# A change to a kernel

A Trainium2 kernel in raw Bass. Each change is traced through the code before it is run; then its result is given, and at the end why.

## The inputs

From the reference program:

~~~python
D_MODEL = 2048
BATCH = 1
SEQ = 256
DEPTH = 1
N_MEM = 256
BRANCH_W = 1024
N_BRANCH = 3
CHUNK = 128
SG_GROUPS = 8
SG_GROUP_W = BRANCH_W // SG_GROUPS
SSM_GROUP_W = 16
SSM_GROUPS = BRANCH_W // SSM_GROUP_W
SSM_STATE = 64
XA_HEADS = 4
XA_HEAD_DIM = BRANCH_W // XA_HEADS
N_IN = 7 * BRANCH_W + N_BRANCH * D_MODEL
EPS = 1e-6
DT_MIN = 1e-3
DT_MAX = 1e-1
EIG_CLIP = 1e-4
N_MIXERS = 2
GRID_W = 64
N_HEADS = 16
HEAD_DIM = D_MODEL // N_HEADS
WIN_H_MAX = 8
WIN_W = 16
CONV_WIDTH = 31
D_FF = 4 * D_MODEL
N_CONV_LAYERS = (DEPTH + N_MIXERS - 1) // N_MIXERS
N_NA_LAYERS = DEPTH // N_MIXERS
NORM_EPS = 1e-5
_drawn_inputs = setup_inputs
def setup_inputs(seed=0):
    out = dict(first_inputs(seed))
    for name, value in second_inputs(seed + 1).items():
        if name != "x":
            out[name + "_2"] = value
    return out
def setup_inputs(seed=0):
    import zlib
    import numpy as np
    out = dict(_drawn_inputs(seed))
    spreads = {}
    factors = {'mem_norm_g': 8.0,
     'sg_ln_g': 18.998,
     'sg_ln_b': 64.0,
     'ssm_a_re': 64.0,
     'ssm_a_im': 27.88,
     'ssm_log_dt': 28.112,
     'ssm_b_re': 38.296,
     'ssm_b_im': 38.296,
     'ssm_c_re': 37.992,
     'ssm_c_im': 38.536,
     'glu_w': 16.614,
     'glu_b': 64.0,
     'norm_mix_g_2': 6.061,
     'norm_ffn_g_2': 3.997,
     'final_norm_g_2': 7.809,
     'conv_b_pw1_2': 6.134,
     'conv_b_dw_2': 10.161,
     'conv_ln_g_2': 5.571,
     'conv_ln_b_2': 6.591,
     'conv_b_pw2_2': 4.078,
     'sg_b': 3.342}
    for name, (base, spread) in spreads.items():
        noise = np.random.default_rng([zlib.crc32(name.encode()), seed]).standard_normal(out[name].shape)
        drawn = base * np.exp(spread * noise) if base else spread * noise
        out[name] = __import__('jax').numpy.asarray(drawn.astype(out[name].dtype))
    for name, factor in factors.items():
        out[name] = (out[name] * factor).astype(out[name].dtype)
    return out
~~~

## The kernel

This version passes the check below. Parts that the changes do not touch are left out, as marked.

~~~python
import math
from contextlib import ExitStack
import numpy as np
import concourse.bass as bass
from concourse import mybir
F32 = mybir.dt.float32
F32R = mybir.dt.float32r
I32 = mybir.dt.int32
ALU = mybir.AluOpType
ACT = mybir.ActivationFunctionType
AX = mybir.AxisListType.X
T = 256
RAW, WN = 7, 4
CH = 1024
# ... lines 15 to 25 left out
        self.stage, self.t, self.kind, self.name, self.idx, self.nch = stage, t, kind, name, idx, nch
        self.banks, self.before, self.members = [], [], ()
        self.end = self.half = self.comb = self.evac = self.col = self.grp = 0
        self.tells = False
NEAR_S5 = ("au", "ag", "g0", "b0", "xg")
def plan():
# ... lines 32 to 58 left out
    def together(stage, name, members, per, kpc):
        nonlocal b
        lead = Job(stage, 0, "G", name, 0, 16 // kpc)
        lead.members, lead.kpc = members, kpc
# ... lines 63 to 89 left out
        for bk in banks:
# ... lines 91 to 149 left out
        for i, at in enumerate((6, 9, 12, 15, 15, 15)):
# ... lines 151 to 153 left out
    for t in range(4, 16):
        one("p2", t, "W", "w_p2", t, 2)
    for q in range(4):
        if q == 0:
            group(*[Job("up", t, "W", "w_up", t, 2) for t in range(4)])
        for t in range(0 if q else 4, 16):
            one("up", 16 * q + t, "W", "w_up", 16 * q + t, 2)
# ... lines 161 to 166 left out
NC = len(STEP)
ENDED = {}
for _j in JOBS:
    if _j.kind != "G":
# ... lines 171 to 173 left out
    return AT[stage, t].end
def first(stage, t=0):
    return next(c for c in range(NC) if STEP[c][0] is AT[stage, t])
P1, P1_END = first("p1g"), end("cv", 15)
# ... lines 178 to 184 stand in the diff
    LOW_V[_c] = LOW_V.get(_c - 1, 0) + (_c not in ON_POOL and _c not in PLAIN)
    LOW_G[_c] = LOW_G.get(_c - 1, 0) + (_c in ON_POOL)
RX = 10
X_N = (11, 12, 13, 14, 15, 16, 18, 20, 22, 24)
# ... lines 189 to 201 left out
    def wait_ge(self, sem, v):
        if self.seen.get(id(sem), 0) < v:
            self.e.wait_ge(sem, v)
            self.seen[id(sem)] = v
    def own(self):
        self.n += 1
        return 1
class HiLo:
    def __init__(self, both, n):
        self.hi, self.lo = both[:, 0:n, :], both[:, n:2 * n, :]
        self.both = both.rearrange("p (h n) t -> p h n t", h=2)
def taps_plan():
    lanes, nxt, done, have, at, n_done = {}, 0, set(), 0, {}, 0
# ... lines 215 to 256 left out
COPIES = [(r, g) for r in range(4) for g in range(4)]
# ... lines 258 to 261 left out
LN2 = P1_END
# ... lines 263 to 267 left out
def _build(nc, a, out, ctx):
# ... lines 269 to 272 left out
    def at(name, off, n, dt=F32):
        return nc.alloc_sbuf_tensor_at(name, [128, n], dt, offset=base + off)[:, :]
# ... lines 275 to 286 left out
    wh = at("wh", o_wh, WN * CH, F32R).rearrange("p (s n) -> p s n", s=WN)
# ... lines 288 to 293 left out
    Xf = tiles("Xf", o_X, 16)
    Mf = tiles("Mf", o_M, 16)
    cst = at("cst", o_C, NCONST)
    o = o_C + NCONST * 4
    ones = at("ones", o, 128)
# ... lines 299 to 302 left out
    o_scr = o
# ... lines 304 to 320 left out
    by_cos, by_sin = [[pair2(f"turned_{name}{i}", at_k)
                       for i, at_k in enumerate([o_YB + (12 + k) * K1] + [o_YX + (e + k) * K1 for e in early] +
# ... lines 323 to 327 left out
    KT = tiles("KT", o_X + 8 * K1, 8)
# ... lines 329 to 331 left out
    F0 = tiles("F0", o_F, 16)
    upad = [at(f"upad{i}", o_F + 28 * K1 + i * 1152, 286) for i in range(4)]
    F1 = tiles("F1", o_YB, 16)
    fold = [tiles(f"fold{i}", o_F + (8 + 4 * i) * K1, 4) for i in range(2)]
    wide = [at(f"wide{i}", o_F + i * 1152, 288) for i in range(6)]
    shifted = [at(f"shifted{i}", o_YA + i * 4 * 284 * 4, 4 * 284).rearrange("p (g x) -> p g x", g=4) for i in range(6)]
    xt = at("xt", o_M, 4096).rearrange("p (h n) -> p h n", h=2)
    finB = at("finB", o_YB, 2048)
    unseen = [at(f"unseen{h}", o_F + (20 + 2 * h) * K1, 512) for h in range(2)]
    extra = [at(f"extra{i}", o_F + (33 + i) * K1, T) for i in range(2)]
# ... lines 342 to 347 stand in the diff
    gate_x = [at(f"gate_x{g}", o_X + 4 * g * K1 if g < 3 else o_scr, 1024).rearrange("p (h n) -> p h n", h=2)
              for g in range(4)]
    gate_b = [at(f"gate_b{g}", o_YX + 4 * g * K1, 1024).rearrange("p (h n) -> p h n", h=2) for g in range(4)]
    hp0 = HiLo(Yr[:, 0:32, :], 16)
# ... lines 352 to 358 left out
    h1 = HiLo(Hr, 16)
# ... lines 360 to 366 left out
    st = small[:, 32:64]
    rs_x, rs_mem = st[:, 0:2], st[:, 2:4]
    mA = keep[0]
    rows_sq = st[:, 18:26].rearrange("p (h g) -> p h g", h=2)
    rows_part, rows_r = st[:, 26:28], st[:, 28:30]
    def cv(name, i=0):
        off = C_OFF[name][0] + i
        return cst[:, off:off + 1]
# ... lines 375 to 382 left out
    def row(ap):
        return ap.rearrange("p (o t) -> p o t", o=1)
# ... lines 385 to 389 left out
    s_v, s_a, s_p = sem("s_v"), sem("s_a"), sem("s_p")
# ... lines 391 to 414 left out
    s_psq, s_f0, s_fsq, s_xsq = sem("s_psq"), sem("s_f0"), sem("s_fsq"), sem("s_xsq")
    s_psum, s_fsum, s_xfp, s_xsum = sem("s_psum"), sem("s_fsum"), sem("s_xfp"), sem("s_xsum")
    s_mx, s_h1h, s_h1l = sem("s_mx"), sem("s_h1h"), sem("s_h1l")
    s_grp, s_unit, s_dg, s_wide, s_xf15 = sem("s_grp"), sem("s_unit"), sem("s_dg"), sem("s_wide"), sem("s_xf15")
    s_wdw, s_hb, s_pad, s_conv = sem("s_wdw"), sem("s_hb"), sem("s_pad"), sem("s_conv")
    s_zero, s_fold = sem("s_zero"), sem("s_fold")
    s_away = sem("s_away")
    s_shift = [sem(f"s_shift{i}") for i in range(3)]
    s_piv, s_mA, s_ctr, s_lsq, s_lnm = sem("s_piv"), sem("s_mA"), sem("s_ctr"), sem("s_lsq"), sem("s_lnm")
    s_lneps, s_lnroot, s_lns, s_lsil, s_cph, s_cpl = (sem("s_lneps"), sem("s_lnroot"), sem("s_lns"), sem("s_lsil"),
                                                      sem("s_cph"), sem("s_cpl"))
# ... lines 426 to 439 left out
    def of(j):
        return bank[j.banks[0]][:, j.col:j.col + T]
    def slot(t):
        return bank[4 + t % 2][:, 0:T]
# ... lines 444 to 448 left out
    def sync(e):
# ... lines 450 to 473 left out
        for c in range(1, NC + 1):
# ... lines 475 to 480 left out
            if c in (1, 3, 5, 7):
                i = c // 2
                e.dma_start(Mf[:, 4 * i:4 * i + 4, :], a["memT"][:, 4 * i:4 * i + 4, :]).then_inc(s_mem[i], 16)
# ... lines 484 to 491 left out
            if c >= OUT - 10 and (c - OUT + 10) % 4 == 0 and c < OUT + 6:
# ... lines 493 to 497 left out
                e.dma_start(Xf[:, 4 * i:4 * i + 4, :], a["xT"][:, 4 * i:4 * i + 4, :]).then_inc(s_xa[i], 16)
            if c == FFN + 8:
                w.wait_ge(s_lnm, 1)
# ... lines 501 to 508 left out
    def gpsimd(e):
        w = Waits(e)
        def low(c):
            if c not in ON_POOL:
                return
# ... lines 514 to 519 stand in the diff
                            ALU.subtract).then_inc(s_low_g, 1)
        def tables(n):
            k = n // 4 * 4 + Q_ORDER[n % 4]
            cs = wcs[n % 2]
            d, p = (x.rearrange("p r (a b) -> p r a b", a=16) for x in (cs, wpt))
            def sides(r, j):
                return (tab[:, 0, r, k, :][:, :, None].broadcast_to((128, 16, 16)),
                        tab[:, 1, j, k, :][:, None, :].broadcast_to((128, 16, 16)))
# ... lines 528 to 537 left out
            e.tensor_tensor(cs[:, 0, :], cs[:, 0, :], wpt[:, 1, :], ALU.subtract)
# ... lines 539 to 543 left out
        for c in range(1, NC):
# ... lines 545 to 553 left out
            if c == P1 + 10:
                w.wait_ge(s_mx, 16)
                for i in range(6):
                    e.memset(wide[i], 0.0).then_inc(s_zero, 1)
# ... lines 558 to 561 left out
    def scalar(e):
# ... lines 563 to 588 left out
        def evac(j):
# ... lines 590 to 626 left out
            elif j.stage in ("g2", "g1"):
# ... lines 628 to 632 left out
                for h in range(2):
                    e.activation(gate[:, h, :], bank[j.banks[h]], ACT.Tanh, scale=0.5).then_inc(s_evac, 1)
# ... lines 635 to 653 left out
            elif j.stage == "out":
# ... lines 655 to 659 left out
                if t >= 2:
                    w.wait_ge(s_f0, t - 1)
                half(j, kept(j))
            elif j.stage == "a":
# ... lines 664 to 667 left out
                e.activation(kept(j), of(j), ACT.Identity, bias=cv("bpw1", t)).then_inc(s_evac, 1)
            elif j.stage == "gt":
                done(w, j)
                w.wait_ge(s_hb, 1)
                if t >= 4:
                    w.wait_ge(s_pad, t - 3)
# ... lines 674 to 682 stand in the diff
                e.activation(Mf[:, t, :], bank[j.banks[0]][:, 0:T], ACT.Identity, scale=0.5,
                             bias=cv("bdw", t)).then_inc(s_evac, 1)
            elif j.stage == "p2":
                if t == 0:
                    e.preload_act_table(ACT.Sqrt)
                w.wait_ge(s_comb, j.comb)
                e.activation(h2.hi[:, t, :], Xf[:, t, :], ACT.Copy, scale=cv("ffn", t)).then_inc(s_h2h, 1)
                if t >= 8:
                    w.wait_ge(s_fqs, t - 7)
                e.activation(scrB[t % 8], Xf[:, t, :], ACT.Square).then_inc(s_fq, 1)
            elif j.stage == "up":
# ... lines 694 to 701 left out
                e.activation(hid.hi[:, t % 16, :], kept(j), ACT.Copy).then_inc(s_hidh, 1)
# ... lines 703 to 796 left out
        def copied(t, pairs):
            i = ON_PE.index(t)
            w.wait_ge(s_pad, t + 1)
            for r, g in pairs:
                e.activation(shifted[i][32 * r:32 * r + 32, g, :], wide[i][32 * g:32 * g + 32, r:r + 284],
                             ACT.Copy).then_inc(s_shift[i % 3], 4)
# ... lines 803 to 806 left out
        def norm_conv():
            conv_squares(6)
            high(LN2 + 2)
            w.wait_ge(s_lneps, 1)
            e.activation(st[:, 10:12], st[:, 10:12], ACT.Sqrt).then_inc(s_lnroot, 1)
            e.preload_act_table(ACT.Silu)
            high(LN2 + 3)
            for n, (t0, nt) in enumerate(NORMED):
                val = bank[4 + n % 2][:, 0:nt * T].rearrange("p (n t) -> p n t", n=nt)
                w.wait_ge(s_lns, n + 1)
                if n >= 2:
                    w.wait_ge(s_cpl, n - 1)
                for t in range(t0, t0 + nt):
                    e.activation(val[:, t - t0, :], Mf[:, t, :], ACT.Silu, scale=cv("lng", t),
                                 bias=cv("lnb", t)).then_inc(s_lsil, 1)
                w.wait_ge(s_lsil, t0 + nt)
                e.activation(cp.hi[:, t0:t0 + nt, :], val, ACT.Copy).then_inc(s_cph, 1)
                if n >= 3:
                    high(LN2 + 1 + n)
# ... lines 826 to 928 left out
    def vector(e):
        w = Waits(e)
        def low(c):
            if c in ON_POOL or c in PLAIN:
                return
            w.wait_ge(s_hi, HIGH[c])
            e.tensor_tensor(wl[:, c % RAW, :], raw[:, c % RAW, :], wh[:, c % WN, :].bitcast(F32),
                            ALU.subtract).then_inc(s_low_v, 1)
# ... lines 937 to 977 left out
        def gated(j, n, other, pair, scale=None):
# ... lines 979 to 988 left out
        def evac(j):
            t, bk = j.t, bank[j.banks[0]]
# ... lines 991 to 1030 left out
            elif j.stage == "glu":
                add_half(j, kept(j))
                w.wait_ge(s_comb, j.comb)
                e.tensor_scalar(kept(j), kept(j), cv("glub", t), 0.5, ALU.add, ALU.mult).then_inc(s_glb, 1)
# ... lines 1035 to 1043 left out
            elif j.stage == "gt":
                if t == 0:
                    e.tensor_scalar(hb, cvs("bpw1")[:, 16:32], 0.5, None, ALU.mult).then_inc(s_hb, 1)
                taps(("before", j.end))
                if t < 15:
                    w.wait_ge(s_evac, j.evac)
                if t in ON_PE:
                    w.wait_ge(s_zero, ON_PE.index(t) + 1)
                    pad = wide[ON_PE.index(t)]
# ... lines 1053 to 1059 left out
                if t == 15:
                    taps("rest")
                    centre(2)
                    centre(3)
# ... lines 1064 to 1069 stand in the diff
                if t == 14:
# ... lines 1071 to 1088 stand in the diff
                                       ALU.add).then_inc(s_v, w.own())
                w.wait_ge(s_v, w.n)
                e.tensor_tensor(Xf[:, t, :], Xf[:, t, :], bk[:, T:2 * T], ALU.add).then_inc(s_comb, 1)
                w.wait_ge(s_h2h, t + 1)
                w.wait_ge(s_comb, j.comb)
                e.scalar_tensor_tensor(h2.lo[:, t, :], Xf[:, t, :], cv("ffn", t), h2.hi[:, t, :].bitcast(F32), ALU.mult,
                                       ALU.subtract).then_inc(s_h2l, 1)
# ... lines 1096 to 1101 left out
            elif j.stage == "up":
# ... lines 1103 to 1111 left out
                e.tensor_tensor(hid.lo[:, t % 16, :], s, hid.hi[:, t % 16, :].bitcast(F32),
                                ALU.subtract).then_inc(s_hidl, 1)
            elif j.stage == "dn":
# ... lines 1115 to 1121 left out
                for h in range(2):
                    x = xt[:, h, g * 512:g * 512 + 512]
                    e.tensor_tensor(x, x, bank[j.banks[h]], ALU.add).then_inc(s_evac, 1)
# ... lines 1125 to 1362 left out
        def spatial(c):
            i, part = divmod(c - Z, Z_STEP)
            if part == 1:
# ... lines 1366 to 1368 left out
                for g in (2 * i, 2 * i + 1):
                    o = 256 * (g % 2)
                    ins = e.scalar_tensor_tensor(zb[:, g, :].rearrange("p (c t) -> p c t", c=2),
# ... lines 1372 to 1396 left out
        def out_second(t):
            w.wait_ge(s_xa[t // 4], 16)
            w.wait_ge(s_f0, t + 1)
            if t >= 1:
                w.wait_ge(s_xfp, t)
            e.tensor_tensor(scrB[6], Xf[:, t, :], F0[:, t, :], ALU.mult).then_inc(s_v, w.own())
# ... lines 1403 to 1413 left out
        def across(v, n, s_done):
            e.tensor_tensor(dg[:, n:n + 2, :], ident[:, None, :].broadcast_to((128, 2, 128)),
                            v[:, :, None].broadcast_to((128, 2, 128)), ALU.mult).then_inc(s_done, 1)
        def post(c):
            j = AT["out", 15]
            p, ff, xf, xx = (bank[7][:, 2 * i:2 * i + 2] for i in range(4))
            r, a, r2 = st[:, 0:2], st[:, 2:4], st[:, 4:6]
# ... lines 1421 to 1423 left out
            e.scalar_tensor_tensor(Mf[:, 0, :], kept(j), cv("post", 15), Xf[:, 15, :], ALU.mult,
# ... lines 1425 to 1433 left out
            across(r, 0, s_dg)
            w.wait_ge(s_v, w.n)
            e.scalar_tensor_tensor(a, xf, 2.0, a, ALU.mult, ALU.add).then_inc(s_v, w.own())
            w.wait_ge(s_v, w.n)
            e.tensor_tensor(a, a, r, ALU.mult).then_inc(s_v, w.own())
            w.wait_ge(s_v, w.n)
# ... lines 1440 to 1473 stand in the diff
        def taps(c):
            for lane, d, j in TAPS.get(c, ()):
                t = ON_DVE[d]
                ac, pad = bank[4 + lane][:, 0:T], upad[d % 4]
                wj = cst[:, C_OFF["wdw"][0] + t * 31 + j:C_OFF["wdw"][0] + t * 31 + j + 1]
                if j == 0:
# ... lines 1480 to 1483 left out
                    e.tensor_scalar(ac, pad[:, 0:T], wj, cv("bdw", t), ALU.mult, ALU.add).then_inc(s_v, w.own())
                    lane_at[lane] = w.n
                else:
# ... lines 1487 to 1490 left out
                    else:
                        w.wait_ge(s_h1l, t + 1)
                        e.scalar_tensor_tensor(Mf[:, t, :], pad[:, j:j + T], wj, ac, ALU.mult,
                                               ALU.add).then_inc(s_conv, 1)
        def fold_early():
            w.wait_ge(s_ctr, 2)
            w.wait_ge(s_mx, 16)
            e.tensor_tensor(fold[0], Mf[:, 0:4, :], Mf[:, 4:8, :], ALU.add).then_inc(s_fold, 1)
            w.wait_ge(s_lsq, 2)
            e.tensor_tensor(fold[1], F1[:, 0:4, :], F1[:, 4:8, :], ALU.add).then_inc(s_fold, 1)
        def fold_to_one(i, src, n):
            f = fold[i]
            e.tensor_tensor(f[:, 0:2, :], f[:, 0:2, :], f[:, 2:4, :], ALU.add).then_inc(s_fold, 1)
            w.wait_ge(s_fold, n + 1)
            e.tensor_tensor(f[:, 0, :], f[:, 0, :], f[:, 1, :], ALU.add).then_inc(s_fold, 1)
# ... lines 1506 to 1511 stand in the diff
            w.wait_ge(s_mA, 1)
            if t0 >= 13:
                j = AT["cv", t0]
                w.wait_ge(s_mm, j.end)
                w.wait_ge(s_h1l, 16)
                w.wait_ge(s_v, w.n)
                e.scalar_tensor_tensor(Mf[:, t0, :], bank[j.banks[0]][:, 0:T], 0.5, pivot[t0 - 13], ALU.mult,
                                       ALU.subtract).then_inc(s_ctr, 1)
                return
# ... lines 1521 to 1546 stand in the diff
                w.wait_ge(s_wide, 3)
                w.wait_ge(s_ctr, 7)
                w.wait_ge(s_lsq, 7)
                e.tensor_tensor(f, f, row(bank[6][:, 0:T]).broadcast_to((128, nt, T)),
                                ALU.mult).then_inc(s_v, w.own())
            def low_part(n):
                t0, nt = NORMED[n]
                w.wait_ge(s_cph, n + 1)
                e.tensor_tensor(cp.lo[:, t0:t0 + nt, :],
                                bank[4 + n % 2][:, 0:nt * T].rearrange("p (n t) -> p n t", n=nt),
                                cp.hi[:, t0:t0 + nt, :].bitcast(F32), ALU.subtract).then_inc(s_cpl, 1)
            times(0)
            for n, (t0, nt) in enumerate(NORMED):
                f = Mf[:, t0:t0 + nt, :]
                w.wait_ge(s_v, w.n)
                w.wait_ge(s_wide, 4)
                e.tensor_tensor(f, f, row(bank[7][:, T:2 * T]).broadcast_to((128, nt, T)),
                                ALU.subtract).then_inc(s_lns, 1)
                if n + 1 < len(NORMED):
                    times(n + 1)
                if n >= 1:
                    low_part(n - 1)
            low_part(len(NORMED) - 1)
        e.memset(ones, 1.0 / 2048).then_inc(s_ones, 1)
        for i in range(4):
            for t in range(4 * i, 4 * i + 4):
                w.wait_ge(s_x0h, t + 1)
                e.scalar_tensor_tensor(hp0.lo[:, t, :], Xf[:, t, :], cv("pre", t), hp0.hi[:, t, :].bitcast(F32),
                                       ALU.mult, ALU.subtract).then_inc(s_x0l, 1)
# ... lines 1576 to 1579 left out
        for c in range(1, NC + 1):
# ... lines 1581 to 1638 left out
            if g is not None:
                for n in (2 * g, 2 * g + 1):
                    w.wait_ge(s_mgh, n + 1)
                    w.wait_ge(s_mt, n + 1)
                    e.scalar_tensor_tensor(mgp.lo[:, 2 * n:2 * n + 2, :], Mf[:, 2 * n:2 * n + 2, :], 0.5,
                                           mgp.hi[:, 2 * n:2 * n + 2, :].bitcast(F32), ALU.mult,
                                           ALU.subtract).then_inc(s_mgl, 1)
# ... lines 1646 to 1660 left out
            if P1 <= c <= P1_END:
                taps(c)
            if c in (PIVOT + 1, NEXT):
                centre(0 if c == PIVOT + 1 else 1)
            if c == NEXT:
                for t in (13, 14, 15):
# ... lines 1667 to 1677 stand in the diff
                rstd(5, keep[1], 1e-5)
    def tensor(e):
        w = Waits(e)
        ACTS = {"bx": (hp0, s_x0l, 1, 0), "q": (hp0, s_x0l, 1, 0), "av": (hp, s_hl, 2, 0), "k": (mp, s_ml, 2, 0),
# ... lines 1682 to 1684 left out
                "out": (mgp, s_mgl, 2, 0), "p1g": (h1, s_h1l, 1, 0), "a": (h1, s_h1l, 1, 0), "gt": (h1, s_h1l, 1, 0), "p2g": (cp, s_cpl, 0, 0),
                "p2": (cp, s_cpl, 0, 0),
                "up": (h2, s_h2l, 1, 0), "dn": (hid, s_hidl, 1, 0)}
        def low_there(c):
            if c in ON_POOL:
# ... lines 1690 to 1692 left out
        def ready(per, k):
            return k // per + 1 if per else NORMED_FOR[k]
        def chunk(c):
            j, i = STEP[c]
            pair, s_act, per, n0 = ACTS.get(j.stage, (None,) * 4)
            n0 = j.t // 4 * 16 if j.stage == "dn" else n0
            if i == 0:
                if j.stage == "b2":
                    w.wait_ge(s_o, 8)
                for before in j.before:
# ... lines 1703 to 1706 left out
                    elif before is not None:
                        w.wait_ge(s_ctr, before.t - 8)
# ... lines 1709 to 1712 left out
            first_part, last_part = i == 0, i == j.nch - 1
            if j.kind != "W":
                low_there(c)
            if j.kind == "G":
                ins = chunk_for_all(j, i, s, r, pair, s_act, per)
            elif j.kind == "M":
                for kk in range(2):
# ... lines 1720 to 1723 left out
                    for h in range(2):
                        xh = pair.hi[:, k, h * 128:h * 128 + 128]
                        xl = pair.lo[:, k, h * 128:h * 128 + 128]
                        dst = bank[j.banks[h]]
                        e.matmul(dst, xh, rh, start=first_part and kk == 0, stop=False)
                        e.matmul(dst, xh, rl, start=False, stop=False)
                        ins = e.matmul(dst, xl, rh, start=False, stop=last_part and kk == 1)
            elif j.kind == "W":
                dst = bank[j.banks[0]]
                w.wait_ge(s_hi, HIGH[c])
                for kk in range(8):
                    k = 8 * i + kk
                    w.wait_ge(s_act, n0 + ready(per, k))
                    e.matmul(dst.rearrange("p (h t) -> p h t", h=2), wh[:, s, kk * 128:kk * 128 + 128],
                             pair.both[:, :, k, :], start=first_part and kk == 0, stop=last_part and kk == 7,
                             skip_group_check=True)
                low_there(c)
                for kk in range(8):
                    ins = e.matmul(dst[:, 0:T], wl[:, r, kk * 128:kk * 128 + 128], pair.hi[:, 8 * i + kk, :],
                                   start=False, stop=last_part and kk == 7, skip_group_check=True)
            else:
                dst = bank[j.banks[0]]
                for kk in range(8):
                    k = 8 * i + kk
                    w.wait_ge(s_act, n0 + ready(per, k))
                    lh = wh[:, s, kk * 128:kk * 128 + 128]
                    ll = wl[:, r, kk * 128:kk * 128 + 128]
                    e.matmul(dst[:, 0:T], lh, pair.hi[:, k, :], start=first_part and kk == 0, stop=False)
                    e.matmul(dst[:, 0:T], lh, pair.lo[:, k, :], start=False, stop=False)
                    ins = e.matmul(dst[:, 0:T], ll, pair.hi[:, k, :], start=False, stop=last_part and kk == 7)
            ins.then_inc(s_mm, 1)
        def last_chunks():
            j, (pair, s_act, per, n0) = STEP[NC - 1][0], ACTS["dn"]
            for h in range(2):
                for c in range(NC - 4, NC):
                    s, r, i = c % WN, c % RAW, STEP[c][1]
                    low_there(c)
                    for kk in range(2):
                        k = 2 * i + kk
                        w.wait_ge(s_act, j.t // 4 * 16 + k // per + 1)
                        rh = wh[:, s, kk * 512:kk * 512 + 512]
                        rl = wl[:, r, kk * 512:kk * 512 + 512]
                        xh = pair.hi[:, k, h * 128:h * 128 + 128]
                        xl = pair.lo[:, k, h * 128:h * 128 + 128]
                        dst = bank[j.banks[h]]
                        e.matmul(dst, xh, rh, start=False, stop=False)
                        e.matmul(dst, xh, rl, start=False, stop=False)
                        ins = e.matmul(dst, xl, rh, start=False, stop=c == NC - 1 and kk == 1)
                    if h == 1:
                        ins.then_inc(s_mm, 1)
                if h == 0:
# ... lines 1775 to 1783 stand in the diff
                            if before is not None and before.comb:
                                w.wait_ge(s_comb, before.comb)
                            elif before is not None and before.evac:
                                w.wait_ge(s_evac, before.evac)
                            elif before is not None:
                                w.wait_ge(s_ctr, before.t - 8)
# ... lines 1790 to 1795 stand in the diff
                                 skip_group_check=True)
                        ins = e.matmul(both[:, 0:T], ll, pair.hi[:, k, :], start=False, stop=z, skip_group_check=True)
# ... lines 1798 to 1808 stand in the diff
                ins = e.matmul(bank[7][:, col + h:col + h + 1], src[:, h * 128:h * 128 + 128], ones[:, 0:1],
                               start=first_part and h == 0, stop=False, skip_group_check=True)
            return ins
        def mean(src):
            w.wait_ge(s_ones, 1)
            e.matmul(bank[7][:, 0:T], ones, src, start=True, stop=True).then_inc(s_mean, 1)
        def mean_squares(n):
            w.wait_ge(s_ones, 1)
            w.wait_ge(s_sum, n)
            w.wait_ge(s_rstd, n - 1)
            for t in range(4 // n):
                ins = stats(sq0[:, t, :], 0, first_part=t == 0)
            ins.then_inc(s_mean, 1)
        def norm_across(n):
            w.wait_ge(s_xdg, n)
            e.matmul(bank[7][:, 0:T], ones, dg[:, 0:2, :], start=True, stop=True).then_inc(s_rb, 1)
        def bu(tt):
# ... lines 1826 to 1830 left out
            for r in range(2):
                for q in range(4):
                    ins = e.matmul(bank[S5_BANK[q]][:, r * T:(r + 1) * T], Bs[32 * q:32 * q + 32, r, tt, :],
                                   uT[32 * q:32 * q + 32, tt, :], start=True, stop=True)
            ins.then_inc(s_bu, 1)
        def cy(tt):
# ... lines 1837 to 1842 left out
            for i, (r, by, part) in enumerate(((0, 0, 0), (1, 0, 1), (1, 1, 0))):
                for q in range(4):
                    ins = e.matmul(bank[6][32 * q:32 * q + 32, 0:T], Cs[:, r, 4 * tt + q, :],
                                   states(tt, q)[by][:, part, :], start=i == 0, stop=i == 2)
            ins.then_inc(s_cy, 1)
        def softmax(c):
            h, i = divmod(c - ATT, 12)
            n, s = 2 * h + i // 5, i // 5
            if i < 10 and i % 5 == 0:
# ... lines 1852 to 1856 left out
                for d in range(2):
                    ins = e.matmul(bank[7][:, 0:T], qT[:, 2 * h + d, s * 128:s * 128 + 128], KT[:, 2 * h + d, :],
                                   start=d == 0, stop=d == 1)
                ins.then_inc(s_sc, 1)
            elif i < 10 and i % 5 == 4:
                w.wait_ge(s_soft, n + 1)
                w.wait_ge(s_id, 1)
                for m in range(2):
                    ins = e.transpose(bank[7][:, 256 + m * 128:256 + m * 128 + 128], Pb[s][:, m * 128:m * 128 + 128],
                                      ident)
                ins.then_inc(s_tr, 1)
            elif i >= 10:
# ... lines 1869 to 1872 left out
                for m in range(2):
                    ins = e.matmul(bank[7][:, 0:T], Vn[:, m, n * 128:n * 128 + 128], pT[:, m, :], start=m == 0,
                                   stop=m == 1)
                ins.then_inc(s_pv, 1)
        def taps(c, j):
            w.wait_ge(s_raw[c % RAW], 16 * (c // RAW + 1))
            w.wait_ge(s_shift[j.idx % 3], 64 * (j.idx // 3 + 1))
            for m in range(8):
                for g in range(4):
                    n = 32 * (8 * g + m)
                    ins = e.matmul(bank[j.banks[0]][32 * g:32 * g + 32, 0:T], raw[:, c % RAW, n:n + 32],
                                   shifted[j.idx][:, g, 4 * m:4 * m + T], start=m == 0, stop=m == 7)
            ins.then_inc(s_mm, 1)
        def sum_of(bk, src, ts, first_part=False, last_part=False):
            for t in ts:
# ... lines 1888 to 1906 stand in the diff
            e.matmul(bank[6][:, 0:T], unit, dg[:, 0:2, :], start=True, stop=True).then_inc(s_wide, 1)
            w.wait_ge(s_dg, 4)
            e.matmul(bank[7][:, T:2 * T], unit, dg[:, 2:4, :], start=True, stop=True).then_inc(s_wide, 1)
        for c in range(NC):
# ... lines 1911 to 1914 left out
            if c in (BIAS + 1, BIAS + 3):
# ... lines 1916 to 1920 left out
                e.matmul(bank[7], ones, sgw[:, 4 * h:4 * h + 4, :], start=True, stop=True).then_inc(s_wsum, 1)
            if Z <= c < Z + 4 * Z_STEP and (c - Z) % Z_STEP == 0:
# ... lines 1923 to 1927 left out
                for g in (2 * i, 2 * i + 1):
                    for h in range(2):
                        o = 256 * (g % 2) + 128 * h
                        ins = e.matmul(bank[7][:, o:o + 128], vn[:, h, g * 128:g * 128 + 128], sgw[:, g, :], start=True,
                                       stop=True)
                ins.then_inc(s_zmm, 1)
# ... lines 1934 to 1944 left out
            if g is not None:
                w.wait_ge(s_mg, 16 + g + 1)
                w.wait_ge(s_m, 32)
                for n in (2 * g, 2 * g + 1):
                    if n >= 2:
                        w.wait_ge(s_mt, n - 1)
                    for i in range(4):
                        f, h = n % 2 * 2 + i // 2, i % 2
                        ins = e.transpose(bank[4 + n % 2][:, i * 128:i * 128 + 128],
                                          gate_x[g][:, h, f * 128:f * 128 + 128], ident)
                    ins.then_inc(s_tm, 1)
            if c == POST:
                w.wait_ge(s_xsum, 16)
                stats(extra[1], 6, first_part=True)
                w.wait_ge(s_psum, 15)
                stats(keep[0], 0)
                w.wait_ge(s_xf15, 1)
                stats(Mf[:, 0, :], 4)
                w.wait_ge(s_psq, 16)
                stats(scrB[3], 0).then_inc(s_mean, 1)
                w.wait_ge(s_fsq, 16)
                stats(scrB[5], 2)
                w.wait_ge(s_xfp, 15)
                stats(keep[2], 4)
                w.wait_ge(s_fsum, 15)
                stats(extra[0], 2).then_inc(s_mean, 1)
                w.wait_ge(s_unit, 1)
                w.wait_ge(s_s5y, 8)
                w.wait_ge(s_dg, 1)
                e.matmul(bank[6][:, 0:T], unit, dg[:, 0:2, :], start=True, stop=True).then_inc(s_wide, 1)
                w.wait_ge(s_eps, 4)
                w.wait_ge(s_dg, 2)
                e.matmul(bank[7][:, T:2 * T], unit, dg[:, 2:4, :], start=True, stop=True).then_inc(s_wide, 1)
            if c == PIVOT:
                conv_done(w, range(4))
# ... lines 1980 to 1986 stand in the diff
                mean(keep[0])
            if FFN + 6 <= c < FFN + 22 and (c - FFN) % 2 == 0:
                n = (c - FFN - 6) // 2
                w.wait_ge(s_comb, AT["p2", 15].comb)
# ... lines 1991 to 1993 left out
                for i in range(4):
                    ins = e.transpose(bank[4 + n % 3][:, i * 128:i * 128 + 128],
                                      Xf[:, n // 2 * 4 + i, n % 2 * 128:n % 2 * 128 + 128], ident)
                ins.then_inc(s_tx, 1)
# ... lines 1998 to 2090 left out
~~~

## The check

Each version is built for the chip and then run in the instruction-level simulator with its race detector on. The run must end, and the outputs must be finite and agree with the reference within bounds. A version can fail by a data race, a semaphore race, a deadlock, NaN or inf, wrong values, a read of memory that it has not written, or a refusal by the build. The simulator fills memory that was never written with NaN and refuses most reads of bytes that still belong to an earlier tile.

## Change 1, to the kernel above

~~~diff
--- before.py
+++ after.py
@@ -178,7 +178,7 @@
 def ended(c, stage):
     return next((j for j in ENDED.get(c, ()) if j.stage == stage), None)
 PLAIN = {c for c in range(NC) if STEP[c][0].kind == "C"}
-ON_POOL = set(range(P1 + 3, P1_END + 12)) - set(range(P1_END, P1_END + 2)) - PLAIN
+ON_POOL = set(range(P1 + 3, P1_END + 12)) - set(range(P1_END, P1_END + 1)) - PLAIN
 LOW_V, LOW_G, HIGH = {}, {}, {}
 for _c in range(NC):
     HIGH[_c] = HIGH.get(_c - 1, 0) + (_c not in PLAIN)
@@ -342,6 +342,7 @@
     keep = [at(f"keep{i}", o_F + 16 * K1 + i * K1, T) for i in range(4)]
     scrB = [at(f"scrB{i}", o_F + 20 * K1 + i * K1, T) for i in range(8)]
     pivot = keep[1:4]
+    two = at("two", o_scr, 512).rearrange("p (n t) -> p n t", n=2)
     dg = at("dg", o_F + 35 * K1, 512).rearrange("p (n t) -> p n t", n=4)
     unit = at("unit", o_F + 37 * K1, 128)
     bank = [ctx.enter_context(nc.psum_tensor(f"bank{i}", [128, 512], F32))[:, :] for i in range(8)]
@@ -514,6 +515,8 @@
             w.wait_ge(s_hi, HIGH[c])
             if c >= P1 + 3:
                 w.wait_ge(s_rstd, 4)
+            if c == P1_END + 1:
+                w.wait_ge(s_ctr, 6)
             if c >= P1_END + 2:
                 w.wait_ge(s_wide, 4)
             e.tensor_tensor(wl[:, c % RAW, :], raw[:, c % RAW, :], wh[:, c % WN, :].bitcast(F32),
@@ -674,9 +677,9 @@
                 e.activation(of(j) if t >= 14 else kept(j), of(j), ACT.Tanh, scale=0.5,
                              bias=hb[:, t:t + 1]).then_inc(s_evac, 1)
                 if t == 15:
-                    copied(15, [(n, n) for n in range(4)])
                     conv_squares(2)
                     conv_squares(3)
+                    copied(15, COPIES[0:8])
             elif j.stage == "cv" and t < 13:
                 w.wait_ge(s_mm, j.end)
                 w.wait_ge(s_h1l, 16)
@@ -1064,6 +1067,8 @@
                     w.wait_ge(s_ctr, 3)
                     w.wait_ge(s_fold, 1)
                     e.tensor_tensor(fold[0], fold[0], Mf[:, 8:12, :], ALU.add).then_inc(s_fold, 1)
+                    w.wait_ge(s_fold, 3)
+                    fold_to_one(0, Mf, 3)
                     w.wait_ge(s_evac, j.evac)
                 e.scalar_tensor_tensor(pad[:, 15:271], of(j) if t >= 14 else kept(j), 1.0, kept(AT["a", t]), ALU.add,
                                        ALU.mult).then_inc(s_pad, 1)
@@ -1071,18 +1076,12 @@
                     fold_early()
                 if t == 15:
                     w.wait_ge(s_pad, 16)
-                    for r, g in COPIES:
-                        if g != r:
-                            e.tensor_scalar(shifted[5][32 * r:32 * r + 32, g, :],
-                                            wide[5][32 * g:32 * g + 32, r:r + 284], 1.0, None,
-                                            ALU.mult).then_inc(s_shift[2], 4)
-                    w.wait_ge(s_fold, 3)
-                    fold_to_one(0, Mf, 3)
+                    for r, g in COPIES[8:16]:
+                        e.tensor_scalar(shifted[5][32 * r:32 * r + 32, g, :],
+                                        wide[5][32 * g:32 * g + 32, r:r + 284], 1.0, None,
+                                        ALU.mult).then_inc(s_shift[2], 4)
                     w.wait_ge(s_lsq, 3)
                     e.tensor_tensor(fold[1], fold[1], F1[:, 8:12, :], ALU.add).then_inc(s_fold, 1)
-                    w.wait_ge(s_fold, 7)
-                    w.wait_ge(s_lsq, 4)
-                    fold_to_one(1, F1, 7)
             elif j.stage == "p2":
                 done(w, j)
                 e.scalar_tensor_tensor(Xf[:, t, :], bk[:, 0:T], cv("bpw2", t), Xf[:, t, :], ALU.add,
@@ -1440,34 +1439,49 @@
             e.tensor_tensor(a, xx, a, ALU.add).then_inc(s_v, w.own())
             w.wait_ge(s_v, w.n)
             e.tensor_scalar(r2, a, 0.0, 1e-5, ALU.max, ALU.add).then_inc(s_eps, 1)
-            half6 = bank[6][:, T:2 * T]
-            def x1a(t):
+            def x1a(t, n=1):
                 w.wait_ge(s_wide, 1)
-                w.wait_ge(s_f0, t + 1)
-                e.tensor_tensor(half6, F0[:, t, :], bank[6][:, 0:T], ALU.mult).then_inc(s_v, w.own())
-            def x1(t):
+                w.wait_ge(s_f0, t + n)
+                e.tensor_tensor(two[:, 0:n, :], F0[:, t:t + n, :], row(bank[6][:, 0:T]).broadcast_to((128, n, T)),
+                                ALU.mult).then_inc(s_v, w.own())
+            def x1(t, n=1):
                 w.wait_ge(s_v, w.n)
-                e.tensor_tensor(Xf[:, t, :], Xf[:, t, :], half6, ALU.add).then_inc(s_v, w.own())
+                e.tensor_tensor(Xf[:, t:t + n, :], Xf[:, t:t + n, :], two[:, 0:n, :], ALU.add).then_inc(s_v, w.own())
+            def times(t):
+                w.wait_ge(s_wide, 2)
+                if t >= 2:
+                    w.wait_ge(s_h1l, t - 1)
+                w.wait_ge(s_v, w.n)
+                e.scalar_tensor_tensor(slot(t), Xf[:, t, :], cv("mix", t), bank[7][:, T:2 * T], ALU.mult,
+                                       ALU.mult).then_inc(s_mx, 1)
+            def low_part(t):
+                w.wait_ge(s_mx, t + 1)
+                w.wait_ge(s_h1h, t + 1)
+                e.tensor_tensor(h1.lo[:, t, :], slot(t), h1.hi[:, t, :].bitcast(F32),
+                                ALU.subtract).then_inc(s_h1l, 1)
             w.wait_ge(s_root, 4)
             e.reciprocal(r2, r2).then_inc(s_rstd, 1)
             w.wait_ge(s_rstd, 4)
             across(r2, 2, s_dg)
             x1a(0)
             x1(0)
-            for t in range(16):
-                w.wait_ge(s_wide, 2)
-                if t >= 2:
-                    w.wait_ge(s_h1l, t - 1)
-                w.wait_ge(s_v, w.n)
-                e.scalar_tensor_tensor(slot(t), Xf[:, t, :], cv("mix", t), bank[7][:, T:2 * T], ALU.mult,
-                                       ALU.mult).then_inc(s_mx, 1)
-                if t < 15:
-                    x1a(t + 1)
-                    x1(t + 1)
-                w.wait_ge(s_mx, t + 1)
-                w.wait_ge(s_h1h, t + 1)
-                e.tensor_tensor(h1.lo[:, t, :], slot(t), h1.hi[:, t, :].bitcast(F32),
-                                ALU.subtract).then_inc(s_h1l, 1)
+            times(0)
+            x1a(1)
+            x1(1)
+            low_part(0)
+            times(1)
+            x1a(2, 2)
+            low_part(1)
+            x1(2, 2)
+            for t in range(2, 16, 2):
+                times(t)
+                times(t + 1)
+                if t < 14:
+                    x1a(t + 2, 2)
+                low_part(t)
+                if t < 14:
+                    x1(t + 2, 2)
+                low_part(t + 1)
             for i in range(4):
                 e.memset(upad[i], 0.0).then_inc(s_v, w.own())
         lane_at = {}
@@ -1506,6 +1520,10 @@
             w.wait_ge(s_fold, n + 2)
             w.wait_ge(s_ctr, 4)
             e.tensor_tensor(f[:, 0, :], f[:, 0, :], src[:, 12, :], ALU.add).then_inc(s_fold, 1)
+        def add_to_fold(i, src, t, n, s_there, v):
+            w.wait_ge(s_fold, n)
+            w.wait_ge(s_there, v)
+            e.tensor_tensor(fold[i][:, 0, :], fold[i][:, 0, :], src[:, t, :], ALU.add).then_inc(s_fold, 1)
         def centre(n):
             t0, nt = CENTRED[n]
             m = Mf[:, t0:t0 + nt, :]
@@ -1521,26 +1539,23 @@
             conv_done(w, range(t0, t0 + nt))
             e.tensor_tensor(m, m, row(mA).broadcast_to((128, nt, T)), ALU.subtract).then_inc(s_ctr, 1)
         def norm_conv():
-            m, sq = st[:, 14:16], st[:, 16:18]
+            m, sq = st[:, 14:16], bank[7][:, 2:4]
             mm, rs, mr = st[:, 8:10], st[:, 10:12], st[:, 12:14]
-            w.wait_ge(s_lsq, 6)
-            e.tensor_tensor(fold[1][:, 1, :], F1[:, 13, :], F1[:, 14, :], ALU.add).then_inc(s_fold, 1)
             centre(6)
-            low(LN2)
             w.wait_ge(s_lnm, 1)
-            e.tensor_scalar(st[:, 14:18], bank[7][:, 0:4], 1.0, None, ALU.mult).then_inc(s_v, w.own())
+            e.tensor_scalar(m, bank[7][:, 0:2], 1.0, None, ALU.mult).then_inc(s_v, w.own())
             w.wait_ge(s_v, w.n)
             e.tensor_tensor(mm, m, m, ALU.mult).then_inc(s_v, w.own())
+            w.wait_ge(s_lnm, 2)
             w.wait_ge(s_v, w.n)
             e.scalar_tensor_tensor(rs, sq, 1e-5, mm, ALU.add, ALU.subtract).then_inc(s_lneps, 1)
             w.wait_ge(s_lnroot, 1)
             e.reciprocal(rs, rs).then_inc(s_v, w.own())
             w.wait_ge(s_v, w.n)
+            across(rs, 0, s_dg)
             e.tensor_tensor(mr, m, rs, ALU.mult).then_inc(s_v, w.own())
-            across(rs, 0, s_dg)
             w.wait_ge(s_v, w.n)
             across(mr, 2, s_dg)
-            low(LN2 + 1)
             def times(n):
                 t0, nt = NORMED[n]
                 f = Mf[:, t0:t0 + nt, :]
@@ -1667,11 +1682,16 @@
                     e.tensor_scalar(pivot[t - 13], mA, cv("bdw", t), None, ALU.subtract).then_inc(s_v, w.own())
             if c == LN2 - 2:
                 centre(4)
+                w.wait_ge(s_fold, 7)
+                w.wait_ge(s_lsq, 4)
+                fold_to_one(1, F1, 7)
             if c == LN2 - 1:
                 centre(5)
-                w.wait_ge(s_ctr, 6)
-                w.wait_ge(s_fold, 6)
-                e.tensor_tensor(fold[0][:, 1, :], Mf[:, 13, :], Mf[:, 14, :], ALU.add).then_inc(s_fold, 1)
+                add_to_fold(0, Mf, 13, 10, s_ctr, 5)
+                add_to_fold(0, Mf, 14, 11, s_ctr, 6)
+                add_to_fold(1, F1, 13, 12, s_lsq, 5)
+                add_to_fold(1, F1, 14, 13, s_lsq, 6)
+                low(LN2)
             if c == LN2:
                 norm_conv()
             if c == FFN + 3:
@@ -1775,9 +1795,11 @@
                     ins.then_inc(s_first, 1)
         def chunk_for_all(lead, i, s, r, pair, s_act, per):
             n = len(lead.members)
+            s_high = s_h1h if lead.stage == "p1g" else s_cph
             for kk in range(lead.kpc):
                 k = lead.kpc * i + kk
-                w.wait_ge(s_act, ready(per, k))
+                apart = lead.stage == "p1g" or k < 2
+                w.wait_ge(s_high if apart else s_act, ready(per, k))
                 for m, j in enumerate(lead.members):
                     if k == 0:
                         for before in j.before:
@@ -1790,6 +1812,10 @@
                     o = (kk * n + m) * 128
                     lh, ll = wh[:, s, o:o + 128], wl[:, r, o:o + 128]
                     a, z = k == 0 and j.col == 0, k == 15
+                    if apart:
+                        e.matmul(of(j), lh, pair.hi[:, k, :], start=a, stop=False, skip_group_check=True)
+                        e.matmul(of(j), ll, pair.hi[:, k, :], start=False, stop=False, skip_group_check=True)
+                        continue
                     if j.kind == "W":
                         both = bank[j.banks[0]]
                         e.matmul(both.rearrange("p (h t) -> p h t", h=2), lh, pair.both[:, :, k, :], start=a, stop=z,
@@ -1798,11 +1824,15 @@
                         if z and j.tells:
                             ins.then_inc(s_grp, 1)
                         continue
-                    e.matmul(of(j), lh, pair.hi[:, k, :], start=a, stop=False, skip_group_check=True)
-                    e.matmul(of(j), lh, pair.lo[:, k, :], start=False, stop=False, skip_group_check=True)
-                    ins = e.matmul(of(j), ll, pair.hi[:, k, :], start=False, stop=z, skip_group_check=True)
-                    if z and j.tells:
-                        ins.then_inc(s_grp, 1)
+                if apart:
+                    w.wait_ge(s_act, ready(per, k))
+                    for m, j in enumerate(lead.members):
+                        o = (kk * n + m) * 128
+                        dst = bank[j.banks[0]][:, T:2 * T] if j.kind == "W" else of(j)
+                        ins = e.matmul(dst, wh[:, s, o:o + 128], pair.lo[:, k, :], start=False, stop=k == 15,
+                                       skip_group_check=True)
+                        if k == 15 and j.tells:
+                            ins.then_inc(s_grp, 1)
             return ins
         def stats(src, col, first_part=False):
             for h in range(2):
@@ -1888,19 +1918,14 @@
                 ins = e.matmul(bank[bk][:, 0:T], ones, src[:, t, :], start=first_part and t == ts[0],
                                stop=last_part and t == ts[-1])
             return ins
-        def sums_conv():
+        def norm_conv():
             w.wait_ge(s_mA, 1)
-            w.wait_ge(s_fold, 6)
+            w.wait_ge(s_fold, 12)
             stats(fold[0][:, 0, :], 0, first_part=True)
-            w.wait_ge(s_fold, 10)
+            w.wait_ge(s_fold, 14)
             stats(fold[1][:, 0, :], 2)
-        def norm_conv():
-            w.wait_ge(s_fold, 11)
-            stats(fold[0][:, 1, :], 0)
-            w.wait_ge(s_fold, 12)
-            stats(fold[1][:, 1, :], 2)
             w.wait_ge(s_ctr, 7)
-            stats(Mf[:, 15, :], 0)
+            stats(Mf[:, 15, :], 0).then_inc(s_lnm, 1)
             w.wait_ge(s_lsq, 7)
             stats(F1[:, 15, :], 2).then_inc(s_lnm, 1)
             w.wait_ge(s_dg, 3)
@@ -1980,7 +2005,6 @@
                 w.wait_ge(s_eps, 4)
                 sum_of(7, Mf, range(4), first_part=True, last_part=True).then_inc(s_piv, 1)
             if c == LN2:
-                sums_conv()
                 norm_conv()
             if c == FFN + 3:
                 w.wait_ge(s_fqs, 16)
~~~

### Trace

1. The hunks in order.
- `ON_POOL`: chunk P1_END+1 (LN2+1) moves from Vector to Pool.
- `two`: a 2 KiB view at `o_scr`.
- Pool `low`: waits `s_ctr` 6 at LN2+1.
- Scalar "gt" t=15: squares come first, then `COPIES[0:8]` into `shifted[5]`.
- Vector "gt" t=15: `fold_to_one(0)` moves earlier, `COPIES[8:16]` are done here, and `fold_to_one(1)` leaves.
- `post`: `half6` becomes `two`, and x1 goes in pairs.
- `add_to_fold` is new. Vector `norm_conv` now waits `s_lnm` at 1 and 2 and reads `sq` from bank 7.
- Vector loop: folds and `low(LN2)` at LN2-2 and LN2-1.
- `chunk_for_all`: the hi products are issued before the lo product, on `s_h1h`/`s_cph`.
- Tensor `norm_conv` absorbs `sums_conv`; the fold counts become 12 and 14.

2. Pool low. Does LN2+1 still get exactly one producer? `low` on Vector returns for c in `ON_POOL`, the explicit `low(LN2+1)` is gone, and `LOW_V`/`LOW_G` are recomputed from the set. Pool waits `s_hi` at HIGH[LN2+1]. `s_ctr` 6 comes from `centre(5)` on Vector at LN2-1, which needs only earlier chunks, so Pool closes no cycle. The loop lines that call Pool's `low` are left out.

3. `low(LN2)` now stands before `centre(6)`. It needs the Scalar high of LN2, whose wh slot was last used by chunk LN2-4. That chunk needs neither `s_ctr` 7 nor this low. The waits just before it, `s_lsq` 5 and 6, come from squares of t=13 and 14, and those need `s_ctr` 5 and 6, already issued. The old code also waited `s_lsq` 6 before `centre(6)`. No cycle appears.

4. `two`. `gate_x[3]` at `o_scr` spans 1024 floats (4096 bytes), so 2048 bytes lie inside an area already in use. Its last readers there are the Tensor transposes for g=3. They feed `s_tm` and the gated products the "out" stage consumes through `s_mgl`, and `x1a` waits `s_wide` 1, issued after the POST statistics. Other tenants of `o_scr` (lines 304 to 320) are left out. Who writes `two` before `x1` reads it? `x1a` does, and `x1` waits `s_v` at w.n.

5. The x1 loop by hand.
- `x1a(0)`, `x1(0)`, then `times(0)` waits for `s_v`, so `x1(0)` has finished reading `two` before `x1a(1)` rewrites it. `times(1)` does the same before `x1a(2,2)`.
- t=2: `times(2)` waits `s_h1l` 1 and `times(3)` waits 2; both low parts were issued earlier. `x1a(4,2)` follows `times(3)`, which waited for `x1(2,2)`. Then come `low_part(2)`, `x1(4,2)`, `low_part(3)`.
- t=8: `times(8)` needs 7 and `times(9)` needs 8, and 8 low parts (0 to 7) are issued.
- t=12: `x1a(14,2)` waits `s_f0` 16, then `x1(14,2)`.
- t=14: `times(14)` needs 13 and `times(15)` needs 14, both available; no further x1.
Slots alternate between banks 4 and 5. Scalar may read bank 5 for t+1 while Vector reads bank 4 for t, which are different banks. `x1a` has one PSUM input (bank 6), F0 in SBUF and shape [128, n, 256] throughout, so it is legal.

6. `shifted[5]`. Does the count reach the Tensor wait 64*(5//3+1)=128? Index 2 gave 64. Scalar now adds 8*4=32 and Vector 8*4=32, so 128. `COPIES` is ordered by r, so Scalar writes row blocks 0 and 1 and Vector 2 and 3: disjoint, and all 16 pairs. Both wait `s_pad` 16. Scalar reaches `copied` after squares that need `s_ctr` 3 and 4; `centre(2)` and `centre(3)` precede on Vector. Scalar's evacuation precedes those squares, so Vector's `s_evac` wait is met.

7. Fold counts. `fold_early` gives 2, the addition of Mf[8:12] gives 3, and `fold_to_one(0, Mf, 3)` gives 4, 5, 6 with its own waits. The fold[1] addition gives 7. At LN2-2, `fold_to_one(1, F1, 7)` gives 10. The four `add_to_fold` calls wait 10, 11, 12, 13 and end at 14. fold[0] is complete at 12 and fold[1] at 14, which are Tensor's waits. Mf 13 and 14 are guarded by `s_ctr` 5 and 6, F1 13 and 14 by `s_lsq` 5 and 6. Column 15 is added by the last two `stats`, so 16 columns enter each sum.

8. Bank 7 in `norm_conv`. Tensor increments `s_lnm` after `stats(Mf[:, 15, :], 0)`, waits `s_lsq` 7, then writes columns 2:4. Vector, after `s_lnm` 1, reads `bank[7][:, 0:2]`. Does anything order that read with the write of columns 2:4? `s_lsq` 7 follows `s_ctr` 7 on Scalar and never waits for the read, so nothing does. The bytes are disjoint, but the Trainium skill's PSUM page says that a TensorE write and a VectorE read in one bank and quadrant at once collide on hardware, even at disjoint columns. A byte-level race detector sees no shared bytes. The POST code of the passing version increments `s_mean` after `stats(scrB[3], 0)` and then writes columns 2 to 5 of the same bank, while `post` splits p from ff, xf and xx. That resembles this overlap, but the Vector waits there are left out. This remains the open risk.

9. Values in `norm_conv`. `sq` is read after `s_lnm` 2, with one PSUM input beside `mm` in SBUF. Only the first `stats` has start=True, so column 2 is overwritten at its first write and then accumulates. The unit matmuls wait `s_dg` 3 and 4, issued after `rs` has consumed `sq`. `across(rs)` follows a wait on the reciprocal, and `mr` is waited before `across(mr)`. Vector never overwrites `m`. The chain is sound.

10. `chunk_for_all`. For p1g each k waits `s_h1h` k+1, issues lh*hi and ll*hi per member, waits `s_h1l` k+1 and issues lh*lo. For p2g, k=0 and 1 go apart on `s_cph`; k=2 to 15 take the old double-width matmul. Is the bank's second half valid for W at k=0? The start on `of(j)` clears the whole 2 KiB bank's bits, so the first lo write to T:2T overwrites; from k=2 both halves accumulate. For column-paired jobs all starts fall in the first loop, before any lo write, so no start destroys a lo product.

11. The three-matmul path for non-W members is gone. Could p2g hold such a member at k≥2? The "p2" evacuation adds `bk[:, T:2 * T]` for every t, the W layout, so its members are W. p1g is apart at every k, and `s_grp` fires in member order at k=15. `ins` is set on every path. The `before` waits at k=0 still precede each first write.

12. Weighing. Counts, slots and accumulation bits all close. The riskiest new access is Vector's read of bank 7 columns 0:2 beside Tensor's write of 2:4. The bytes are ordered by `w.wait_ge(s_lnm, 1)` and `w.wait_ge(s_lnm, 2)`, but the bank is not. Behind it is the unseen tenancy of `o_scr`. The forecast is a pass, with a bank-level data race as the main alternative.

Verdict before the run: it passes the check (chance of passing: 79 in 100).

### Result

The version failed with a data race.

~~~text
PsumBankConflict: PSUM bank conflict (core 0): DVE READ(bank7) and the earlier PE WRITE(bank7) both use PSUM bank 7, partitions 0-31, and nothing orders them: the earlier instruction is PE instruction #6796 and engine DVE is only synchronized with PE instructions through #6794.
Prior Instruction I-17726 :  PE Matmult out=[dt.float32@bank7_set+3:[[512, 128], [1, 1]]] in=[dt.float32@ones_57_set:[[128, 128], [1, 1]], dt.float32@F1_108_set+3968:[[4096, 128], [1, 128]]] start_tensor_calc=False stop_tensor_calc=False tile_size=(128, 128) tile_position=(0, 0)  update:S[s_lnm]++1
Current Instruction I-8510 : DVE TensorScalarPtr wait:S[s_lnm]>=1 out=[dt.float32@small_59_set+46:[[64, 128], [1, 2]]] in=[dt.float32@bank7_set:[[512, 128], [1, 2]], 1] op0=AluOpType.mult reverse0=False op1=AluOpType.bypass reverse1=False apply_transpose=False is_tensor_scalar_addr=False is_scalar_tensor_tensor=False is_tensor_tensor_scan=False negate_second_output=False  update:S[s_v]++1
~~~

## Trying a fix

Step 8 found it: DVE I-8510 reads bank 7 after `s_lnm` 1 (PE #6794); PE #6796, I-17726, writes column 3. The read needs `s_lnm` 2; moving `sq` risks unseen bank tenants. The sync wait at FFN+8 kept count 1, which no longer covers `F1[:, 15, :]`.

~~~diff
--- before.py
+++ after.py
@@ -499,5 +499,5 @@
                 e.dma_start(Xf[:, 4 * i:4 * i + 4, :], a["xT"][:, 4 * i:4 * i + 4, :]).then_inc(s_xa[i], 16)
             if c == FFN + 8:
-                w.wait_ge(s_lnm, 1)
+                w.wait_ge(s_lnm, 2)
                 w.wait_ge(s_rstd, 5)
                 e.dma_start(finB, a["finB"]).then_inc(s_sg, 16)
@@ -1543,9 +1543,8 @@
             mm, rs, mr = st[:, 8:10], st[:, 10:12], st[:, 12:14]
             centre(6)
-            w.wait_ge(s_lnm, 1)
+            w.wait_ge(s_lnm, 2)
             e.tensor_scalar(m, bank[7][:, 0:2], 1.0, None, ALU.mult).then_inc(s_v, w.own())
             w.wait_ge(s_v, w.n)
             e.tensor_tensor(mm, m, m, ALU.mult).then_inc(s_v, w.own())
-            w.wait_ge(s_lnm, 2)
             w.wait_ge(s_v, w.n)
             e.scalar_tensor_tensor(rs, sq, 1e-5, mm, ALU.add, ALU.subtract).then_inc(s_lneps, 1)
~~~

At `s_lnm` 2 every `stats` matmul has ended, and the next bank 7 write waits `s_dg` 4, which follows both Vector reads. Reaching 2 needs only `s_lsq` 7 beyond the first count, and Scalar's squares wait for nothing in this part of `norm_conv`, so no cycle appears. The main risk is a second fault after LN2 that this stop hid, such as the early hi products of p2g. Chance of passing: 87 in 100.

The patched version passed the check.

The run confirms that the two waits together pass; the patched version was not run on a chip. The patch cures the fault: `w.wait_ge(s_lnm, 2)` orders the bank 7 read after the last sum. It gives up the early mean copy, and `mm`, beside the F1 matmuls. Column-0 sums in another bank could keep that, if one is free there; the printed code does not show one. The sync hunk was not tested alone, and the printed lines show no need for it. `finB` and `F1` both start at `o_YB`, but the 2048 floats of `finB` end where `F1[:, 8, :]` begins, so that DMA does not write `F1[:, 15, :]`. The sync queue also waits `s_rstd` 5, and Vector calls `rstd(5, ...)` only after `norm_conv` and its wait for `s_lnm` 2.

## Why change 1 failed

The deciding rule goes by bank and partitions, not bytes: the Trainium skill's PSUM page states it per bank and quadrant. Before the change a single increment on the last `stats` stood before the one read of `bank[7][:, 0:4]`, so no matmul of the sums could still be writing the bank.

On a chip the run could go wrong when the two overlap in time: the page records `PSUM_COLLISION` and wrong data for colliding readers, disjoint columns included. How often these short accesses would meet was not run.

The trace in hindsight. Step 8 found the exact pair, said that nothing orders it, cited the bank rule, and then discounted it with "A byte-level race detector sees no shared bytes", keeping it only as "the open risk". That the detector works by bytes was assumed; nothing printed before the run says so, and the run reported a bank conflict between disjoint columns. Step 12 repeated the error: it called the bytes ordered and the bank not, yet forecast a pass.

The comparison with POST in step 8 leaned on waits not printed, so it could excuse nothing. Splitting the increment should also have prompted a look at every wait for `s_lnm`: the one on the sync queue at FFN+8 kept count 1, whose meaning had changed. The trace does not mention it.

The recounts in steps 6 and 7 hold: `s_shift` 64+32+32=128, folds 12 and 14.

To carry over. When one completion increment is split so that another engine may read part of a PSUM bank early, check that no later TensorE write to that bank and quadrant is left unordered with the read, even at other columns.
